# A change to a kernel

A Trainium2 kernel in raw Bass. Each change is traced through the code before it is run; then its result is given, and at the end why.

## The inputs

From the reference program:

~~~python
D_MODEL = 1024
BATCH = 1
SEQ = 256
DEPTH = 2
DEC_BATCH = 8
DEC_SEQ = 1
PAST_LEN = 1024
PAGE_SIZE = 128
N_A_LAYERS = DEPTH // 2
N_B_LAYERS = DEPTH - N_A_LAYERS
CHUNK = 128
D_SGU = 2 * D_MODEL
SGU_GROUPS = 8
SGU_GROUP_DIM = D_SGU // SGU_GROUPS
N_HEADS = 16
QK_NOPE_DIM = 128
QK_ROPE_DIM = 64
V_HEAD_DIM = 128
Q_LORA_RANK = 384
KV_LORA_RANK = 256
ROPE_THETA = 10000.0
D_FF = -(-8 * D_MODEL // (3 * 256)) * 256
ATTN_SCALE = (QK_NOPE_DIM + QK_ROPE_DIM) ** -0.5
EPS = 1e-6
Q_BLOCK = 128
kernel_name = "yoco_chunk_sgu_mla_decoder_step"
_drawn_inputs = setup_inputs
def setup_inputs(seed: int = 0) -> dict:
    key = jax.random.key(seed)
    ks = jax.random.split(key, 26)
    f32 = jnp.float32
    def w(k, shape, fan_in):
        return jax.random.normal(k, shape, f32) * fan_in ** -0.5
    def gain(k, shape):
        return 1.0 + 0.05 * jax.random.normal(k, shape, f32)
    n_pages = PAST_LEN // PAGE_SIZE
    n_used = DEC_BATCH * n_pages
    n_phys = n_used + max(1, n_used // 4)
    perm = jax.random.permutation(ks[3], n_phys)[:n_used]
    page_table = perm.reshape(DEC_BATCH, n_pages).astype(jnp.int32)
    return {
        "x_prompt": jax.random.normal(ks[0], (BATCH, SEQ, D_MODEL), f32),
        "x_sample": jax.random.normal(ks[1], (DEC_BATCH, DEC_SEQ, D_MODEL), f32),
        "cache_kv_latent": jax.random.normal(ks[2], (n_phys, PAGE_SIZE, KV_LORA_RANK), f32),
        "cache_k_rope": jax.random.normal(ks[4], (n_phys, PAGE_SIZE, QK_ROPE_DIM), f32),
        "page_table": page_table,
        "norm_mix": gain(ks[5], (DEPTH, D_MODEL)),
        "sgu_w_in": w(ks[6], (N_A_LAYERS, D_MODEL, 2 * D_SGU), D_MODEL),
        "sgu_v_norm": gain(ks[7], (N_A_LAYERS, D_SGU)),
        "sgu_w_s": 0.5 * w(ks[8], (N_A_LAYERS, SGU_GROUPS, CHUNK, CHUNK), CHUNK),
        "sgu_b_s": 1.0 + 0.1 * jax.random.normal(ks[9], (N_A_LAYERS, SGU_GROUPS, CHUNK), f32),
        "sgu_w_out": w(ks[10], (N_A_LAYERS, D_SGU, D_MODEL), D_SGU),
        "norm_ffn": gain(ks[11], (DEPTH, D_MODEL)),
        "ffn_w_in": w(ks[12], (DEPTH, D_MODEL, 2 * D_FF), D_MODEL),
        "ffn_w_out": w(ks[13], (DEPTH, D_FF, D_MODEL), D_FF),
        "kv_norm": gain(ks[14], (D_MODEL,)),
        "w_dkv": w(ks[15], (D_MODEL, KV_LORA_RANK + QK_ROPE_DIM), D_MODEL),
        "kv_latent_norm": gain(ks[16], (KV_LORA_RANK,)),
        "w_uk": w(ks[17], (KV_LORA_RANK, N_HEADS, QK_NOPE_DIM), KV_LORA_RANK),
        "w_uv": w(ks[18], (KV_LORA_RANK, N_HEADS, V_HEAD_DIM), KV_LORA_RANK),
        "w_dq": w(ks[19], (N_B_LAYERS, D_MODEL, Q_LORA_RANK), D_MODEL),
        "q_norm": gain(ks[20], (N_B_LAYERS, Q_LORA_RANK)),
        "w_uq": w(ks[21], (N_B_LAYERS, Q_LORA_RANK, N_HEADS * (QK_NOPE_DIM + QK_ROPE_DIM)), Q_LORA_RANK),
        "w_o": w(ks[22], (N_B_LAYERS, N_HEADS * V_HEAD_DIM, D_MODEL), N_HEADS * V_HEAD_DIM),
        "final_norm": gain(ks[23], (D_MODEL,)),
    }
def setup_inputs(seed=0):
    import zlib
    import numpy as np
    out = dict(_drawn_inputs(seed))
    spreads = {}
    factors = {'q_norm': 8.0}
    for name, (base, spread) in spreads.items():
        noise = np.random.default_rng([zlib.crc32(name.encode()), seed]).standard_normal(out[name].shape)
        drawn = base * np.exp(spread * noise) if base else spread * noise
        out[name] = __import__('jax').numpy.asarray(drawn.astype(out[name].dtype))
    for name, factor in factors.items():
        out[name] = (out[name] * factor).astype(out[name].dtype)
    return out
~~~

## The kernel

This version passes the check below. Parts that the changes do not touch are left out, as marked.

~~~python
from contextlib import ExitStack
import numpy as np
import concourse.bass as bass
from concourse import mybir
F32 = mybir.dt.float32
F32R = mybir.dt.float32r
I32 = mybir.dt.int32
ACT = mybir.ActivationFunctionType
ALU = mybir.AluOpType
AX = mybir.AxisListType.X
P = 128
D = 1024
NP_, NS = 256, 8
T = NP_ + NS
KD = D // P
# ... lines 16 to 20 left out
H = 16
PAIRS = H // 2
LAT, ROPE, NOPE = 256, 64, 128
KL = LAT // P
QR = 384
KQ = QR // P
# ... lines 27 to 35 left out
BLK = 8
SLAB = BLK * P
RING = 4
AHEAD = 3
BANKS = 4
FO = 3
X2_AT = 24736
# ... lines 43 to 49 stand in the diff
    _n += _chunks
SLABS = _s
NORMS = [("mix0", D, KD), ("v", DS, KS), ("ffn0", D, KD), ("mix1", D, KD), ("q", QR, KQ), ("lat", LAT, KL),
         ("ffn1", D, KD), ("final", D, KD)]
NQ = {name: q for q, (name, _, _) in enumerate(NORMS)}
ACC0 = [sum(n for _, _, n in NORMS[:q]) for q in range(len(NORMS))]
SQ0 = [sum(n for _, _, n in NORMS[:q]) for q in range(len(NORMS))]
STEPS = 2
def wait(eng, sem, c, i=0, k=0):
    if isinstance(i, int):
        if c + k * i > 0:
            eng.wait_ge(sem, c + k * i)
    else:
        eng.wait_ge(sem, i * k + c if k else c)
def build(nc, xT, w_stream, w_uv, gains, v_gain, lat_gain, q_gain, wsT, ws00_in, bs, cosT, sinT, w_ukT, pages, table,
          y_out, c_out, kr_out, v_out):
    with ExitStack() as ctx:
        def sb(name, shape, dt=F32, c=ctx):
            return c.enter_context(nc.sbuf_tensor(name, shape, dt))
        def sem(name):
            return ctx.enter_context(nc.semaphore(name))
        ps = ctx.enter_context(nc.psum_tensor("ps", [P, 8, 512], F32))
# ... lines 72 to 80 left out
        Ra, Rc, yr, total, cosb, sinb = (work[:, x, :] for x in range(6))
        sq = sb("sq", [P, 2, T])
        tt = sb("tt", [P, 3, T])
# ... lines 84 to 88 left out
        gl = sb("gl", [P, KL, 1])
# ... lines 90 to 127 left out
        ohi = sb("ohi", [P, H, T], F32R)
        olo = sb("olo", [P, H, T], F32R)
        qrhi = sb("qrhi", [P, PAIRS, T], F32R)
        qrlo = sb("qrlo", [P, PAIRS, T], F32R)
        cT = sb("cT", [P, KL, T])
        kr = sb("kr", [P, T])
        cThi = sb("cThi", [P, KL, NP_], F32R)
        cTlo = sb("cTlo", [P, KL, NP_], F32R)
        krzhi = sb("krzhi", [P, 2, NP_], F32R)
        krzlo = sb("krzlo", [P, 2, NP_], F32R)
        pg = sb("pg", [P, BUFS, PAGES, PAGE])
        qsl = sb("qsl", [P, KL, NS, H])
        qsr = sb("qsr", [P, 2, NS, H])
        qns = sb("qns", [P, H, NS])
        swap = work[:, 6, 0:P]
# ... lines 143 to 148 left out
        cqhi, vhi, pthi, khi = parts(xhi[:])
        cqlo, vlo, ptlo, klo = parts(xlo[:])
        acc = ps[:, 5, 0:T]
        Rq = tt[:, 2, :]
        pr = tt[:].rearrange("p a t -> p (a t)")[:, 0:6 * P].rearrange("p (e k) -> p e k", e=2)
# ... lines 154 to 157 left out
        qlt = flat[:, 0:4 * LAT].rearrange("p (a c) -> p a c", a=4)
        qrs = flat[:, 7 * T:7 * T + PAIRS * NS].rearrange("p (a s) -> p a s", a=PAIRS)
# ... lines 160 to 179 left out
        raw_ready = [sem(f"raw_ready{r}") for r in range(RING)]
        raw_first, hi_first, lo_first, xg_done = map(sem, ("raw_first", "hi_first", "lo_first", "xg_done"))
        h_in = [sem(f"h_in{q}") for q in range(KD // 2)]
        gains_in, sgu_in, rope_in, uk_in, uv_in, tab_in = map(
            sem, ("gains_in", "sgu_in", "rope_in", "uk_in", "uv_in", "tab_in"))
        pages_ready = [sem(f"pages_ready{r}") for r in range(BUFS)]
        v_saved, ckr_saved, y_saved = map(sem, ("v_saved", "ckr_saved", "y_saved"))
        const_done, wsm_done = map(sem, ("const_done", "wsm_done"))
        hi_ready, lo_ready, slab_used = map(sem, ("hi_ready", "lo_ready", "slab_used"))
        psum_read = sem("psum_read")
        sq_done, acc_done, sum_done, root_done, norm_step, rms_ready = map(
            sem, ("sq_done", "acc_done", "sum_done", "root_done", "norm_step", "rms_ready"))
        xhi_done, xlo_done = map(sem, ("xhi_done", "xlo_done"))
        gelu_done, wshi_done, wslo_done, vsr_done, vs_done, vt_done, vthi_done, vtlo_done = map(
            sem, ("gelu_done", "wshi_done", "wslo_done", "vsr_done", "vs_done", "vt_done", "vthi_done", "vtlo_done"))
        mix_done, mixr_done, mbs_done, gt_done, ghi_done, glo_done = map(
# ... lines 196 to 208 stand in the diff
        k_done, khi_done, klo_done, vhi_done, vlo_done = map(
            sem, ("k_done", "khi_done", "klo_done", "vhi_done", "vlo_done"))
        sc_done, max_done, nm_done, exp_done, ri_done, pn_done, pt_done, pthi_done, ptlo_done = map(
            sem, ("sc_done", "max_done", "nm_done", "exp_done", "ri_done", "pn_done", "pt_done", "pthi_done", "ptlo_done"))
        pv_done, ohi_done, olo_done = map(sem, ("pv_done", "ohi_done", "olo_done"))
        ssc_done, snm_done, sexp_done, spt_done, ptc_done, spv_done, os_done = map(
            sem, ("ssc_done", "snm_done", "sexp_done", "spt_done", "ptc_done", "spv_done", "os_done"))
        new_done, nst_done, nsn_done, cns_done, wz_done, mn_done, dd_done, ww_done, sum_step, wt_done = map(
            sem, ("new_done", "nst_done", "nsn_done", "cns_done", "wz_done", "mn_done", "dd_done", "ww_done",
                  "sum_step", "wt_done"))
        wnd_done, wtt_done, selw_done, ol_done, olc_done, olt_done, ols_done, uvs_done, ov_done, ovt_done, ohis_done, olos_done = map(
            sem, ("wnd_done", "wtt_done", "selw_done", "ol_done", "olc_done", "olt_done", "ols_done", "uvs_done", "ov_done", "ovt_done",
                  "ohis_done", "olos_done"))
        y_done, hg_done = map(sem, ("y_done", "hg_done"))
        XB = (6, 7, 4)
        X0 = {"mix0": 0, "ffn0": KD, "mix1": 2 * KD, "ffn1": 4 * KD}
        QA_S, QA_N = STAGES["qa"]
        PR_S = STAGES["pr"][0]
        WO_S = STAGES["wo"][0]
        MID = (0, 2, 3, 4, 6, 7, None, None)
        END = (1, None, None, 5, None, None, None, None)
        JOIN = 5
        def wait_query(e, x):
            if (KQ * x + KQ - 1) % BLK == BLK - 1:
                e.wait_ge(slab_used, QA_S + (KQ * x + KQ) // BLK)
            else:
# ... lines 235 to 240 stand in the diff
        @block.sync
        def _(sp):
            xk = xT.rearrange("(k p) t -> p k t", p=P)
            def load(c, i=0, k=0):
                wait(sp, lo_ready, c - RING + 1, i, k)
# ... lines 246 to 258 left out
            sp.dma_start(cosb[:], cosT).then_inc(rope_in, 16)
            sp.dma_start(sinb[:], sinT).then_inc(rope_in, 16)
            sp.dma_start(gl[:].rearrange("p k o -> p (k o)"), lat_gain).then_inc(rope_in, 16)
            sp.dma_start(gq[:].rearrange("p k o -> p (k o)"), q_gain).then_inc(rope_in, 16)
            sp.dma_start(tab[:], table).then_inc(tab_in, 16)
# ... lines 264 to 280 left out
            sp.wait_ge(slab_used, QA_S)
# ... lines 282 to 284 left out
            sp.wait_ge(ql_done, 2)
# ... lines 286 to 364 left out
        def _(act):
# ... lines 366 to 375 left out
            def table(function):
                at = next(tables)
                act.activation(idle[:, at:at + 1], one[:], function)
            def root(name, then=None):
                q = NQ[name]
                act.wait_ge(sum_done, q + 1)
                wait(act, rms_ready, q)
                act.activation(yr[:], ps[:, 4, 0:T], ACT.Abs_reciprocal_sqrt, bias=eps[:, 0:1],
                               scale=1.0 / NORMS[q][1]).then_inc(root_done, 1)
                if then:
                    table(then)
# ... lines 387 to 481 left out
            def residual(stage, name, per):
                s0, n0 = STAGES[stage]
                def chunk(m, i, k):
# ... lines 485 to 488 left out
                    wait(act, psum_read, n0 + m + 1, i, k)
# ... lines 490 to 492 left out
            def ffn_in(layer):
                s0, n0 = STAGES[f"fi{layer}"]
                A0 = KF * layer
                def pair(w, i):
# ... lines 497 to 499 left out
                    act.activation(sq[:, w % 2, :], ps[:, (n0 + 2 * w) % BANKS, 0:T], ACT.Silu).then_inc(silu_done, 1)
                    split(s0 + 2 * w + AHEAD + 1, i, 4)
                    wait(act, act_done, A0 + w + 1, i, 2)
                    act.activation(ahi[:, i * 2 + w, :], ps[:, (n0 + 2 * w + 1) % BANKS, 0:T],
                                   ACT.Copy).then_inc(ahi_done, 1)
# ... lines 505 to 519 left out
            for d in range(KQ):
                split(s0 + d + AHEAD)
                act.wait_ge(cqr_done, d + 1)
# ... lines 523 to 527 left out
            act.wait_ge(lat_done, 1)
            square(NQ["lat"], 0, ps[:, 6, 0:T])
            act.wait_ge(gqs_done, 1)
            for d in range(KQ):
                act.wait_ge(cqs_done, d + 1)
                act.activation(cqhi[:, d, :], ps[:, d, 0:T], ACT.Copy, scale=gq[:, d, :]).then_inc(cqhi_done, 1)
            act.wait_ge(lat_done, 2)
            square(NQ["lat"], 1, ps[:, 7, 0:T])
            split(s0 + 2 + AHEAD)
            def splits_up_to(c, done):
                for x in range(done, c):
                    split(x)
# ... lines 540 to 572 stand in the diff
                act.wait_ge(sc_done, 2 * p)
                act.activation(khi, key_views(4), ACT.Copy).then_inc(khi_done, 1)
            def values_high(p):
                act.wait_ge(slab_used, PR_S + p + 1)
                act.wait_ge(pv_done, p)
                act.activation(vhi, key_views(1), ACT.Copy).then_inc(vhi_done, 1)
            def exponentials(p, e):
                act.wait_ge(nm_done, 2 * p + e + 1)
                for part, (lo, hi_) in enumerate(((0, P), (P, 3 * P))):
                    act.activation(pr[:, e, lo:hi_], pr[:, e, lo:hi_], ACT.Exp, bias=nmh[:, e, part:part + 1],
                                   accum_out=rsh[:, e, part:part + 1]).then_inc(exp_done, 1)
            def turned_high(p, e):
                act.wait_ge(pt_done, 2 * p + e + 1)
                act.wait_ge(pv_done, p)
                act.activation(pthi[:, e, :], ps[:, 2 + e, 0:3 * P], ACT.Copy).then_inc(pthi_done, 1)
            def heads_high(p):
                act.wait_ge(pv_done, p + 1)
                act.activation(ohi[:, 2 * p:2 * p + 2, 0:NP_], key_views(0), ACT.Copy).then_inc(ohi_done, 1)
            def sample_exponentials(s):
                act.wait_ge(snm_done, s + 1)
                act.wait_ge(spt_done, s)
                act.activation(ps_, ps[:, 5, 0:2 * P], ACT.Exp, bias=nms[:, s:s + 1],
                               accum_out=rss[:, s:s + 1]).then_inc(sexp_done, 1)
            def sample_turned(s):
                act.wait_ge(spt_done, s + 1)
                act.wait_ge(spv_done, s)
                act.activation(pT, key_views(6)[:, :, 0:P], ACT.Copy).then_inc(ptc_done, 1)
            def sample_out(s):
# ... lines 601 to 606 stand in the diff
                    act.wait_ge(qlt_done, 1)
                    act.activation(qsl[:, 0].rearrange("p s (g j) -> p s g j", j=4),
                                   ps[:, 6, :].rearrange("p (g j s) -> p s g j", g=4, j=4)[:, 0:NS],
                                   ACT.Copy).then_inc(qsla_done, 1)
                if p and END[p - 1] is not None:
                    sample_turned(END[p - 1])
                exponentials(p, 1)
                if p == PAIRS - 1:
                    act.wait_ge(uvs_done, 1)
                    act.activation(ov, ps[:, 6, :], ACT.Copy).then_inc(ov_done, 1)
# ... lines 617 to 619 left out
                if p == JOIN + 1:
                    act.wait_ge(ol_done, 1)
                    act.activation(olt, ps[:, 7, :], ACT.Copy).then_inc(olc_done, 1)
# ... lines 623 to 628 left out
                else:
                    act.wait_ge(ovt_done, 1)
                    act.activation(ohi[:, :, NP_:T], ps[:, 4, :].rearrange("p (h s) -> p h s", h=H)[:, :, 0:NS],
                                   ACT.Copy).then_inc(ohis_done, 1)
# ... lines 633 to 636 left out
                if p == JOIN:
                    act.wait_ge(dd_done, 2)
                    act.activation(ww, dd, ACT.Exp).then_inc(ww_done, 1)
# ... lines 640 to 648 left out
        def _(dve):
            def lo_of(out, full, hi):
                return dve.tensor_tensor(out, full, hi.bitcast(F32), ALU.subtract)
            def add_square(q, m, i=0, k=0):
# ... lines 653 to 655 left out
                if isinstance(i, int) and m == 0:
                    dve.tensor_copy(acc, sq[:, 0, :]).then_inc(acc_done, 1)
                    return
                wait(dve, acc_done, ACC0[q] + m, i, k)
# ... lines 660 to 662 left out
                dve.tensor_tensor(total[:] if last else acc, acc, sq[:, m % 2, :], ALU.add).then_inc(acc_done, 1)
            def inverse_root(name, R):
                refined(NQ[name], ps[:, 4, 0:T], yr[:], R[:])
            def refined(q, square, y, R):
                dve.wait_ge(root_done, q + 1)
                n = NORMS[q][1]
                dve.scalar_tensor_tensor(out=square, in0=square, scalar=n * EPS, in1=y, op0=ALU.add,
                                         op1=ALU.mult).then_inc(norm_step, 1)
                dve.wait_ge(norm_step, STEPS * q + 1)
                dve.scalar_tensor_tensor(out=square, in0=square, scalar=-0.5 / n, in1=y, op0=ALU.mult,
                                         op1=ALU.mult).then_inc(norm_step, 1)
                dve.wait_ge(norm_step, STEPS * q + 2)
                dve.scalar_tensor_tensor(out=R, in0=square, scalar=1.5, in1=y, op0=ALU.add,
                                         op1=ALU.mult).then_inc(rms_ready, 1)
                dve.wait_ge(rms_ready, q + 1)
            def scaled(out, n, R, i=0, k=0, src=None):
                return dve.tensor_tensor(out, ps[:, n % BANKS, 0:T], R[:], ALU.mult).then_inc(psum_read, 1)
            def prepare(name, m, i=0, k=0):
                at = i * k + m if k else m
                add_square(NQ[name], m, i, k)
                if name != "final":
                    gained(name, m, at, i, k)
            def gained(name, m, at, i=0, k=0):
                per = 2 if name == "mix1" else 1
                for z, (gain, hi, lo) in enumerate(((name, xhi, xlo), ("kv", x2hi, x2lo))[:per]):
                    wait(dve, xhi_done, X0[name] + per * m + z + 1, i, per * k)
# ... lines 689 to 694 stand in the diff
                lo_of(xlo[:, m, :], ps[:, XB[m % 3], 0:T], xhi[:, m, :]).then_inc(xlo_done, 1)
            for m in range(KD):
                if m % 2 == 0:
                    dve.wait_ge(h_in[m // 2], 16)
                if m > 2:
                    dve.wait_ge(xlo_done, m - 2)
                dve.tensor_scalar(ps[:, XB[m % 3], 0:T], h[:, m, :], gn[:, G["mix0"], m, :], None,
                                  ALU.mult).then_inc(xg_done, 1)
# ... lines 703 to 746 left out
            dve.tensor_tensor(vs[:], vsr[:], Rv[:, 0:NS].unsqueeze(1).broadcast_to([P, KS, NS]),
                              ALU.mult).then_inc(vs_done, 1)
            dve.wait_ge(vs_done, 1)
            dve.tensor_tensor(vs[:], vs[:], gv[:].broadcast_to([P, KS, NS]), ALU.mult).then_inc(vs_done, 1)
            dve.wait_ge(vs_done, 2)
            by_group = lambda x: x.rearrange("p (g a) s -> p g (a s)", g=GROUPS)
            dve.tensor_tensor(by_group(mbs[:]), by_group(vs[:]), ws00[:].broadcast_to([P, GROUPS, 2 * NS]),
                              ALU.mult).then_inc(mbs_done, 1)
            dve.wait_ge(mbs_done, 1)
            dve.tensor_tensor(by_group(mbs[:]), by_group(mbs[:]), bsb[:, :, 0:1].broadcast_to([P, GROUPS, 2 * NS]),
                              ALU.add).then_inc(mbs_done, 1)
# ... lines 758 to 788 left out
            def residual(stage, name, per):
                s0, n0 = STAGES[stage]
                def chunk(m, i, k):
# ... lines 792 to 798 left out
            def ffn_in(layer):
                s0, n0 = STAGES[f"fi{layer}"]
                A0 = KF * layer
                def pair(w, i):
# ... lines 803 to 807 left out
                    dve.tensor_tensor(up, up, Ra[:], ALU.mult).then_inc(usc_done, 1)
                    wait(dve, usc_done, A0 + w + 1, i, 2)
                    wait(dve, silu_done, A0 + w + 1, i, 2)
                    dve.tensor_tensor(up, up, sq[:, w % 2, :], ALU.mult).then_inc(act_done, 1)
                    wait(dve, ahi_done, A0 + w + 1, i, 2)
                    lo_of(alo[:, i * 2 + w, :], up, ahi[:, i * 2 + w, :]).then_inc(alo_done, 1)
# ... lines 814 to 827 left out
            for e in range(2):
                other = slice(64 * (1 - e), 64 * (1 - e) + 64)
                dve.memset(krzhi[other, e, :].bitcast(F32), 0.0).then_inc(krz_done, 1)
                dve.memset(krzlo[other, e, :].bitcast(F32), 0.0).then_inc(krz_done, 1)
            dve.wait_ge(rope_in, 64)
            dve.tensor_scalar(gq[:], gq[:], SCALE, None, ALU.mult).then_inc(gqs_done, 1)
            inverse_root("mix1", Ra)
            for d in range(KQ):
                dve.wait_ge(slab_used, s0 + d + 1)
                dve.tensor_tensor(ps[:, d, 0:T], ps[:, d, 0:T], Ra[:], ALU.mult).then_inc(cqr_done, 1)
                add_square(NQ["q"], d)
            s0, n0 = STAGES["kv"]
            def latent(e):
                dve.wait_ge(slab_used, s0 + e + 1)
                c = ps[:, 6 + e, 0:T]
                dve.tensor_tensor(c, c, Ra, ALU.mult).then_inc(lat_done, 1)
            latent(0)
            inverse_root("q", Rq)
            def normed(d):
                dve.tensor_tensor(ps[:, d, 0:T], ps[:, d, 0:T], Rq, ALU.mult).then_inc(cqs_done, 1)
            def normed_low(d):
                dve.wait_ge(cqs_done, d + 1)
                dve.wait_ge(cqhi_done, d + 1)
                dve.scalar_tensor_tensor(out=cqlo[:, d, :], in0=ps[:, d, 0:T], scalar=gq[:, d, :],
                                         in1=cqhi[:, d, :].bitcast(F32), op0=ALU.mult,
                                         op1=ALU.subtract).then_inc(cqlo_done, 1)
# ... lines 854 to 861 left out
            for e in range(KL):
                add_square(NQ["lat"], e)
            kp = ps[:, 3, 0:T]
            dve.wait_ge(slab_used, s0 + 3)
            dve.tensor_tensor(kp, kp, Ra, ALU.mult).then_inc(krs_done, 1)
            dve.wait_ge(krs_done, 1)
            dve.wait_ge(cqlo_done, KQ)
            dve.tensor_tensor(Ra, kp, sinb, ALU.mult).then_inc(krsin_done, 1)
# ... lines 870 to 941 stand in the diff
                lo_of(vlo, key_views(1), vhi).then_inc(vlo_done, 1)
            def maximum(p, e):
                dve.wait_ge(sc_done, 2 * p + e + 1)
                if p:
                    dve.wait_ge(pt_done, 2 * p + e - 1)
                for part, (lo, hi_) in enumerate(((0, P), (P, 3 * P))):
                    dve.tensor_tensor_reduce(out=pr[:, e, lo:hi_], in0=ps[:, 2 + e, lo:hi_], in1=mask[:, lo:hi_], scale=1.0,
                                             scalar=NEG, op0=ALU.add, op1=ALU.max,
                                             accum_out=mxh[:, e, part:part + 1]).then_inc(max_done, 1)
                dve.wait_ge(max_done, 2 * (2 * p + e) + 2)
                dve.tensor_scalar(nmh[:, e, :], mxh[:, e, :], -1.0, None, ALU.mult).then_inc(nm_done, 1)
            def normal(p, e):
# ... lines 954 to 956 left out
                for part, (lo, hi_) in enumerate(((0, P), (P, 3 * P))):
                    dve.tensor_scalar(pr[:, e, lo:hi_], pr[:, e, lo:hi_], rih[:, e, part:part + 1], None,
                                      ALU.mult).then_inc(pn_done, 1)
            def turned_low(p, e):
                dve.wait_ge(pthi_done, 2 * p + e + 1)
                dve.wait_ge(pv_done, p)
                lo_of(ptlo[:, e, :], ps[:, 2 + e, 0:3 * P], pthi[:, e, :]).then_inc(ptlo_done, 1)
            def heads_low(p):
                dve.wait_ge(ohi_done, p + 1)
                lo_of(olo[:, 2 * p:2 * p + 2, 0:NP_], key_views(0), ohi[:, 2 * p:2 * p + 2, 0:NP_]).then_inc(olo_done, 1)
# ... lines 967 to 970 left out
            def differences():
# ... lines 972 to 975 left out
                dve.tensor_tensor(nst, ps[0:NS, 5, 0:P].rearrange("p (s h) -> p s h", s=NS), off_diag[:],
                                  ALU.add).then_inc(nst_done, 1)
# ... lines 978 to 987 left out
            def weights():
                dve.wait_ge(ww_done, 1)
                dve.tensor_tensor(lw, sums, ww[:, 0:4, :], ALU.mult).then_inc(sum_step, 1)
                dve.wait_ge(sum_step, 1)
                dve.tensor_reduce(l4, lw.rearrange("p j h -> p h j"), AX, ALU.add).then_inc(sum_step, 1)
                dve.wait_ge(sum_step, 2)
                dve.tensor_tensor(ll, l4, ww[:, 4, :], ALU.add).then_inc(sum_step, 1)
# ... lines 995 to 998 left out
                dve.tensor_tensor(wt[:, :, 0:H], ww[:, 0:4, :], rr.unsqueeze(1).broadcast_to([NS, 4, H]),
                                  ALU.mult).then_inc(wt_done, 1)
                dve.tensor_tensor(wn, ww[:, 4, :], rr, ALU.mult).then_inc(sum_step, 1)
                dve.wait_ge(sum_step, 5)
                dve.tensor_tensor(wnd, on_diag[:], wn.unsqueeze(1).broadcast_to([NS, NS, H]), ALU.mult).then_inc(wnd_done, 1)
            def spread():
                dve.wait_ge(wtt_done, 1)
# ... lines 1006 to 1012 stand in the diff
                maximum(p, 0)
                maximum(p, 1)
                if p == 0:
                    dve.wait_ge(qlt_done, 2)
                    dve.tensor_copy(qsl[:, 1].rearrange("p s (g j) -> p s g j", j=4),
# ... lines 1018 to 1029 left out
                else:
                    dve.wait_ge(ohis_done, 1)
                    lo_of(olo[:, :, NP_:T], ps[:, 4, :].rearrange("p (h s) -> p h s", h=H)[:, :, 0:NS],
                          ohi[:, :, NP_:T]).then_inc(olos_done, 1)
                if p == JOIN:
                    differences()
                if p == JOIN + 1:
                    dve.wait_ge(olt_done, 1)
                    dve.tensor_copy(ols, ps[:, 5, :].rearrange("p (c s k) -> p c k s", c=KL, s=NS)[:, :, 0:H]).then_inc(
# ... lines 1039 to 1046 left out
            for m in range(0, KD, 2):
                dve.wait_ge(hg_done, m + 2)
                dve.tensor_tensor(h[:, m:m + 2, :], h[:, m:m + 2, :], Ra[:].unsqueeze(1).broadcast_to([P, 2, T]),
                                  ALU.mult).then_inc(y_done, 2)
        @block.tensor
        def _(pe):
# ... lines 1053 to 1056 left out
            def main(c, n, blocks, rhs, i=0, ks=0, kn=0, ready=None, part=None, bank_free=True, bank=None):
                if bank_free and (not part or part[0] == 0):
                    wait(pe, psum_read, n - BANKS + 1, i, kn)
# ... lines 1060 to 1070 left out
            def norm_sum(name):
                q = NQ[name]
                wait(pe, rms_ready, q)
                pe.wait_ge(acc_done, ACC0[q] + NORMS[q][2])
# ... lines 1075 to 1180 left out
            for d in range(KQ):
# ... lines 1182 to 1184 left out
            s0, n0 = STAGES["kv"]
            for e in range(3):
                main(s0 + e, n0 + e, KD, lambda b: (x2hi[:, b, :], x2lo[:, b, :]),
                     ready=x_ready("mix1", 2, 1) if e == 0 else None, bank_free=False, bank=(6, 7, 3)[e])
                if e == 0:
                    norm_sum("q")
            def query_chunk(p, z):
# ... lines 1192 to 1203 stand in the diff
                    if j == 0:
                        pe.wait_ge(lo_ready, s + 1)
                    if x == 0:
                        pe.wait_ge(cqlo_done, b + 1)
                    w = slice(j * P, j * P + P)
                    last = passes(ps[:, z, 0:T], whi[:, s % RING, w], wlo[:, s % RING, w],
                                  cqhi[:, b, :], cqlo[:, b, :], b == 0, b == KQ - 1)
                    if j == BLK - 1:
                        last.then_inc(slab_used, 1)
                    elif b == KQ - 1:
# ... lines 1214 to 1238 stand in the diff
                if p:
                    pe.wait_ge(klo_done, p)
                for c in range(KL):
                    w = slice((KL * e + c) * P, (KL * e + c + 1) * P)
                    last = passes(ps[:, 4, e * NP_:(e + 1) * NP_], whi[:, s, w], wlo[:, s, w], cThi[:, c, :],
                                  cTlo[:, c, :], c == 0, c == KL - 1)
# ... lines 1245 to 1259 left out
            def scores(p):
                pe.wait_ge(klo_done, p + 1)
                if p:
                    pe.wait_ge(ptlo_done, 2 * p)
                for e in range(2):
# ... lines 1265 to 1271 left out
                    last.then_inc(sc_done, 1)
# ... lines 1273 to 1277 left out
            def attend(p):
# ... lines 1279 to 1281 left out
                for e in range(2):
                    pe.wait_ge(ptlo_done, 2 * p + e + 1)
                    w = slice(e * P, e * P + P)
                    passes(ps[:, 0, e * NP_:(e + 1) * NP_], vhi[:, 0, w], vlo[:, 0, w], pthi[:, e, 0:NP_],
                           ptlo[:, e, 0:NP_], True, False)
                    last = passes(ps[:, 0, e * NP_ + P:(e + 1) * NP_], vhi[:, 1, w], vlo[:, 1, w],
                                  pthi[:, e, NP_:3 * P], ptlo[:, e, NP_:3 * P], False, True)
# ... lines 1289 to 1295 stand in the diff
                        last = pe.matmul(ps[32 * j:32 * j + NS, 6 + g // 2, g % 2 * LAT:(g % 2 + 1) * LAT],
                                         qns[:, 4 * g + j, :], ukT[:, 4 * g + j, :], start=True, stop=True)
                    if g % 2:
                        last.then_inc(ql_done, 1)
            def turn_sample_queries():
                pe.wait_ge(qla_done, 1)
                pe.wait_ge(qlb_done, 1)
                for c in range(KL):
                    for g in range(4):
                        last = pe.transpose(ps[:, 6 + c, g * P:(g + 1) * P], qlt[:, g, c * P:(c + 1) * P], ident[:])
                    last.then_inc(qlt_done, 1)
            def sample_scores(s):
                b = s % BUFS
                pe.wait_ge(pages_ready[b], 16 * PAGES * (s // BUFS + 1))
                if s == 0:
                    pe.wait_ge(qsla_done, 1)
                    pe.wait_ge(qslb_done, 1)
                    pe.wait_ge(qsr_done, 6)
# ... lines 1314 to 1378 left out
            def sample_heads():
# ... lines 1380 to 1382 left out
                for g in range(4):
                    for c in range(KL):
                        for j in range(4):
                            hd = 4 * g + j
                            last = pe.matmul(ps[32 * j:32 * j + NS, 6, g * P:(g + 1) * P], ols[:, c, hd, :],
                                             uvraw[:, KL * hd + c, :], start=c == 0, stop=c == KL - 1)
                last.then_inc(uvs_done, 1)
            def turn_sample_heads():
                pe.wait_ge(klo_done, PAIRS)
                pe.wait_ge(ov_done, 1)
# ... lines 1393 to 1404 stand in the diff
                if p == 0:
                    turn_sample_queries()
                if p and END[p - 1] is not None:
                    turn_probs(END[p - 1])
                if p == JOIN + 1:
                    turn_weights()
                if p == PAIRS - 1:
# ... lines 1412 to 1437 left out
            out_product("wo", 2, KS, lambda b: (ohi[:, b, :], olo[:, b, :]), lambda b: pe.wait_ge(olo_done, b // 2 + 1))
            ffn(1)
            q = NQ["final"]
            pe.wait_ge(rms_ready, q)
            pe.wait_ge(acc_done, ACC0[q] + KD - 1)
            pe.matmul(ps[:, 4, 0:T], ones[:], total[:], start=True, stop=False)
            pe.wait_ge(sq_done, SQ0[q] + KD)
            pe.matmul(ps[:, 4, 0:T], ones[:], sq[:, (KD - 1) % 2, :], start=False, stop=True).then_inc(sum_done, 1)
# ... lines 1446 to 1452 left out
def kernel(**inputs):
# ... lines 1454 to 1456 left out
    f32 = np.float32
    w_in = x["sgu_w_in"][0]
    parts = [_slabs(w_in[:, DS:], 1), _slabs(w_in[:, :DS], 1), _slabs(x["sgu_w_out"][0], 2)]
    def ffn(layer):
        w = x["ffn_w_in"][layer]
        both = np.stack([_slabs(w[:, :FF], 1), _slabs(w[:, FF:], 1)], axis=1)
        return [both.reshape(-1, P, SLAB), _slabs(x["ffn_w_out"][layer], FO)]
    parts += ffn(0)
    parts.append(_slabs(x["w_dq"][0], 1))
    parts.append(_slabs(np.concatenate([x["w_dkv"], x["w_dkv"][:, LAT:]], axis=1), 1))
    w_uq = x["w_uq"][0].reshape(KQ, P, H, NOPE + ROPE)
# ... lines 1468 to 1475 stand in the diff
        a, b = 2 * p, 2 * p + 1
        slab = np.concatenate([uk[a], uk[b], np.stack([uv[a, 0], uv[b, 0], uv[a, 1], uv[b, 1]])])
        parts.append(slab.transpose(1, 0, 2).reshape(1, P, SLAB))
    parts.append(_slabs(x["w_o"][0], 2))
    parts += ffn(1)
    w_stream = np.concatenate(parts, axis=0)
    assert w_stream.shape[0] == SLABS
    rows = lambda g: np.ascontiguousarray(g.reshape(-1, P).T)
    gains = np.stack([x["norm_mix"][0], x["norm_mix"][1], x["norm_ffn"][0], x["norm_ffn"][1], x["kv_norm"],
                      x["final_norm"]])
    pos = np.concatenate([np.arange(NP_, dtype=f32), np.full(NS, PAST, f32)])
# ... lines 1487 to 1522 left out
~~~

## The check

Each version is built for the chip and then run in the instruction-level simulator with its race detector on. The run must end, and the outputs must be finite and agree with the reference within bounds. A version can fail by a data race, a semaphore race, a deadlock, NaN or inf, wrong values, a read of memory that it has not written, or a refusal by the build. The simulator fills memory that was never written with NaN and refuses most reads of bytes that still belong to an earlier tile.

## Change 1, to the kernel above

~~~diff
--- before.py
+++ after.py
@@ -43,7 +43,7 @@
 STAGES = {}
 _s = _n = 0
 for _name, _chunks, _slabs in (("v", KS, KS), ("u", KS, KS), ("so", KD, 2 * KD), ("fi0", 0, 2 * KF),
-                               ("fo0", KD, FO * KD), ("dq", KQ, KQ), ("kv", 3, 3), ("qa", 3 * PAIRS, 3 * PAIRS * KQ // BLK), ("pr", 0, PAIRS),
+                               ("fo0", KD, FO * KD), ("dq", KQ, KQ), ("kv", 3, 3), ("qa", 0, 3 * PAIRS * KQ // BLK), ("pr", 0, PAIRS),
                                ("wo", KD, 2 * KD), ("fi1", 0, 2 * KF), ("fo1", KD, FO * KD)):
     STAGES[_name] = (_s, _n)
     _s += _slabs
@@ -196,13 +196,13 @@
             sem, ("mix_done", "mixr_done", "mbs_done", "gt_done", "ghi_done", "glo_done"))
         mbc_done, gsc_done, usc_done = map(sem, ("mbc_done", "gsc_done", "usc_done"))
         silu_done, act_done, ahi_done, alo_done = map(sem, ("silu_done", "act_done", "ahi_done", "alo_done"))
-        swap_done, cqr_done, lat_done, cqs_done, cqhi_done, cqlo_done, krs_done, krsin_done, krswap_done, kr_done, krz_done, krhi_done, krlo_done = map(
-            sem, ("swap_done", "cqr_done", "lat_done", "cqs_done", "cqhi_done", "cqlo_done", "krs_done", "krsin_done", "krswap_done", "kr_done", "krz_done", "krhi_done",
+        swap_done, cqr_done, lat_done, cqs_done, cqhi_done, cqlo_done, krs_done, krsin_done, krswap_done, krsum_done, kr_done, krz_done, krhi_done, krlo_done = map(
+            sem, ("swap_done", "cqr_done", "lat_done", "cqs_done", "cqhi_done", "cqlo_done", "krs_done", "krsin_done", "krswap_done", "krsum_done", "kr_done", "krz_done", "krhi_done",
                   "krlo_done"))
         gqs_done, c_done, ct_done, cthi_done, ctlo_done, zero_done = map(
             sem, ("gqs_done", "c_done", "ct_done", "cthi_done", "ctlo_done", "zero_done"))
-        q_done, qnhi_done, rope_cos, rope_sin, rope_swap, qr_done, qrhi_done = map(
-            sem, ("q_done", "qnhi_done", "rope_cos", "rope_sin", "rope_swap", "qr_done", "qrhi_done"))
+        q_done, qnhi_done, qlow_done, rope_cos, rope_sin, rope_swap, qr_done, qrhi_done, qrlo_done = map(
+            sem, ("q_done", "qnhi_done", "qlow_done", "rope_cos", "rope_sin", "rope_swap", "qr_done", "qrhi_done", "qrlo_done"))
         qns_done, qrs_done, qsr_done, ql_done, qla_done, qlb_done, qlt_done, qsla_done, qslb_done = map(
             sem, ("qns_done", "qrs_done", "qsr_done", "ql_done", "qla_done", "qlb_done", "qlt_done", "qsla_done",
                   "qslb_done"))
@@ -235,6 +235,8 @@
                 e.wait_ge(q_done, x + 1 - (x + 1) // BLK)
         def kr_ready(e):
             e.wait_ge(kr_done, 1)
+        def turned_bank(p):
+            return ps[:, 5 if p % 2 else 3, 0:T]
         def key_views(bank):
             return ps[:, bank, :].rearrange("p (b k) -> p b k", b=2)
         block = ctx.enter_context(nc.Block())
@@ -540,33 +542,36 @@
                 return max(c, done)
             def turned_queries(p):
                 act.wait_ge(qr_done, p + 1)
-                act.activation(qrhi[:, p, :], ps[:, 3, 0:T], ACT.Copy).then_inc(qrhi_done, 1)
+                act.activation(qrhi[:, p, :], turned_bank(p), ACT.Copy).then_inc(qrhi_done, 1)
             def queries(p, done):
-                for x in range(3 * p, 3 * p + 3):
+                done = splits_up_to(QA_S + KQ * 3 * p // BLK + AHEAD + 1, done)
+                for e in range(2):
+                    x = 3 * p + 1 + e
                     done = splits_up_to(QA_S + KQ * x // BLK + AHEAD + 1, done)
-                    if x % 3 < 2:
-                        wait_query(act, x)
-                        act.activation(ohi[:, 2 * p + x % 3, :], ps[:, x % 3, 0:T],
-                                       ACT.Copy).then_inc(qnhi_done, 1)
-                    if x % 3 == 0 and p:
-                        turned_queries(p - 1)
+                    wait_query(act, x)
+                    act.activation(qns[:, 2 * p + e, :], ps[:, 1 + e, NP_:T], ACT.Copy).then_inc(qns_done, 1)
+                    act.activation(ohi[:, 2 * p + e, :], ps[:, 1 + e, 0:T], ACT.Copy).then_inc(qnhi_done, 1)
                 return done
             done = queries(0, QA_S + AHEAD)
-            root("lat", ACT.Exp)
-            done = queries(1, done)
-            act.wait_ge(c_done, KL)
-            act.activation(cThi[:], ps[:, 6:8, 0:NP_], ACT.Copy).then_inc(cthi_done, 1)
-            act.activation(cT[:], ps[:, 6:8, 0:T], ACT.Copy).then_inc(ct_done, 1)
-            done = queries(2, done)
-            kr_ready(act)
+            root("lat")
+            act.wait_ge(krsum_done, 1)
             act.wait_ge(krz_done, 4)
             for e in range(2):
-                act.activation(krzhi[64 * e:64 * e + 64, e, :], kr[64 * e:64 * e + 64, 0:NP_],
+                act.activation(krzhi[64 * e:64 * e + 64, e, :], ps[64 * e:64 * e + 64, 5, 0:NP_],
                                ACT.Copy).then_inc(krhi_done, 1)
-            for p in range(3, PAIRS):
-                done = queries(p, done)
-            act.wait_ge(ql_done, 1)
-            act.activation(qlt[:, 0:2, :], key_views(6), ACT.Copy).then_inc(qla_done, 1)
+            act.activation(kr[:], ps[:, 5, 0:T], ACT.Copy).then_inc(kr_done, 1)
+            done = queries(1, done)
+            table(ACT.Exp)
+            for g in range(1, PAIRS // 2):
+                turned_queries(2 * g - 2)
+                turned_queries(2 * g - 1)
+                done = queries(2 * g, done)
+                if g == 1:
+                    act.wait_ge(c_done, KL)
+                    act.activation(cThi[:], ps[:, 6:8, 0:NP_], ACT.Copy).then_inc(cthi_done, 1)
+                    act.activation(cT[:], ps[:, 6:8, 0:T], ACT.Copy).then_inc(ct_done, 1)
+                done = queries(2 * g + 1, done)
+            turned_queries(PAIRS - 2)
             turned_queries(PAIRS - 1)
             def keys_high(p):
                 act.wait_ge(k_done, p + 1)
@@ -601,6 +606,8 @@
                 act.wait_ge(spv_done, s + 1)
                 act.activation(os_[:, s, :], ps[:, 7, 0:LAT], ACT.Copy).then_inc(os_done, 1)
             keys_high(0)
+            act.wait_ge(ql_done, 1)
+            act.activation(qlt[:, 0:2, :], key_views(6), ACT.Copy).then_inc(qla_done, 1)
             for p in range(PAIRS):
                 exponentials(p, 0)
                 if p == 0:
@@ -689,6 +696,7 @@
                     dve.scalar_tensor_tensor(out=lo[:, at, :], in0=h[:, at, :], scalar=gn[:, G[gain], at, :],
                                              in1=hi[:, at, :].bitcast(F32), op0=ALU.mult,
                                              op1=ALU.subtract).then_inc(xlo_done, 1)
+            dve.memset(ps[:, 5:8, T:512], 0.0).then_inc(zero_done, 1)
             dve.wait_ge(gains_in, 16)
             def first_low(m):
                 dve.wait_ge(xhi_done, m + 1)
@@ -870,72 +878,89 @@
             dve.tensor_tensor(tt[:, 0, :], kp, cosb, ALU.mult).then_inc(psum_read, KQ + 3)
             def keys_turned():
                 dve.wait_ge(krswap_done, 1)
-                dve.tensor_tensor(kr[:], ps[:, 5, 0:T], tt[:, 0, :], ALU.add).then_inc(kr_done, 1)
+                dve.wait_ge(psum_read, QA_N)
+                dve.tensor_tensor(ps[:, 5, 0:T], ps[:, 5, 0:T], tt[:, 0, :], ALU.add).then_inc(krsum_done, 1)
+            def keys_turned_low():
+                dve.wait_ge(krsum_done, 1)
+                kr_ready(dve)
+                for e in range(2):
+                    dve.wait_ge(krhi_done, e + 1)
+                    lo_of(krzlo[64 * e:64 * e + 64, e, :], ps[64 * e:64 * e + 64, 5, 0:NP_],
+                          krzhi[64 * e:64 * e + 64, e, :]).then_inc(krlo_done, 1)
+            def latents():
+                dve.wait_ge(rms_ready, NQ["lat"] + 1)
+                for c in range(KL):
+                    chunk = ps[:, 6 + c, 0:T]
+                    dve.scalar_tensor_tensor(out=chunk, in0=chunk, scalar=gl[:, c, :], in1=Rc, op0=ALU.mult,
+                                             op1=ALU.mult).then_inc(c_done, 1)
+            def latents_low():
+                dve.wait_ge(cthi_done, 1)
+                dve.wait_ge(ct_done, 1)
+                dve.wait_ge(c_done, KL)
+                lo_of(cTlo[:], ps[:, 6:8, 0:NP_], cThi[:]).then_inc(ctlo_done, 1)
+            def query_rope(p):
+                wait_query(dve, 3 * p)
+                if p > 1:
+                    dve.wait_ge(rope_swap, p - 1)
+                    dve.wait_ge(qr_done, p - 1)
+                dve.tensor_tensor(tt[:, 1 + p % 2, :], ps[:, 0, 0:T], sinb, ALU.mult).then_inc(rope_sin, 1)
+                dve.tensor_tensor(sq[:, p % 2, :], ps[:, 0, 0:T], cosb, ALU.mult).then_inc(rope_cos, 1)
             def query_low(p, e):
                 dve.wait_ge(qnhi_done, 2 * p + e + 1)
-                lo_of(olo[:, 2 * p + e, :], ps[:, e, 0:T], ohi[:, 2 * p + e, :]).then_inc(psum_read, 1)
+                lo_of(olo[:, 2 * p + e, :], ps[:, 1 + e, 0:T], ohi[:, 2 * p + e, :]).then_inc(qlow_done, 1)
             def query_turned(p):
-                turned = ps[:, 3, 0:T]
                 dve.wait_ge(rope_cos, p + 1)
                 dve.wait_ge(rope_swap, p + 1)
-                dve.tensor_tensor(turned, turned, sq[:, p % 2, :], ALU.add).then_inc(qr_done, 1)
+                dve.tensor_tensor(turned_bank(p), turned_bank(p), sq[:, p % 2, :], ALU.add).then_inc(qr_done, 1)
+            def query_turned_low(p):
                 dve.wait_ge(qrhi_done, p + 1)
-                lo_of(qrlo[:, p, :], turned, qrhi[:, p, :]).then_inc(psum_read, 1)
-            def queries(p):
-                query_low(p, 0)
-                if p:
-                    query_turned(p - 1)
-                query_low(p, 1)
-                if p == PAIRS - 1:
-                    dve.wait_ge(psum_read, QA_N + 3 * p + 2)
-                    dve.tensor_tensor(qns[:], ohi[:, :, NP_:T].bitcast(F32), olo[:, :, NP_:T].bitcast(F32),
-                                      ALU.add).then_inc(qns_done, 1)
-                plain = ps[:, 2, 0:T]
-                wait_query(dve, 3 * p + 2)
-                dve.tensor_tensor(tt[:, 1 + p % 2, :], plain, sinb, ALU.mult).then_inc(rope_sin, 1)
-                dve.tensor_tensor(sq[:, p % 2, :], plain, cosb, ALU.mult).then_inc(rope_cos, 1)
-            queries(0)
+                lo_of(qrlo[:, p, :], turned_bank(p), qrhi[:, p, :]).then_inc(qrlo_done, 1)
+            query_rope(0)
+            query_low(0, 0)
+            query_low(0, 1)
+            keys_turned()
             inverse_root("lat", Rc)
-            for c in range(KL):
-                chunk = ps[:, 6 + c, 0:T]
-                dve.scalar_tensor_tensor(out=chunk, in0=chunk, scalar=gl[:, c, :], in1=Rc, op0=ALU.mult,
-                                         op1=ALU.mult).then_inc(c_done, 1)
-            queries(1)
-            keys_turned()
-            dve.wait_ge(cthi_done, 1)
-            dve.wait_ge(ct_done, 1)
-            dve.wait_ge(c_done, KL)
-            lo_of(cTlo[:], ps[:, 6:8, 0:NP_], cThi[:]).then_inc(ctlo_done, 1)
-            queries(2)
-            for e in range(2):
-                dve.wait_ge(krhi_done, e + 1)
-                lo_of(krzlo[64 * e:64 * e + 64, e, :], kr[64 * e:64 * e + 64, 0:NP_],
-                      krzhi[64 * e:64 * e + 64, e, :]).then_inc(krlo_done, 1)
-            queries(3)
-            dve.wait_ge(ct_done, 1)
-            dve.wait_ge(ctlo_done, 1)
-            dve.wait_ge(acc_done, ACC0[NQ["lat"]] + KL)
-            dve.memset(ps[:, 5:8, :], 0.0).then_inc(zero_done, 1)
-            queries(4)
-            dve.memset(qsr[ROPE:P, 0], 0.0).then_inc(qsr_done, 1)
-            dve.memset(qsr[0:ROPE, 1], 0.0).then_inc(qsr_done, 1)
-            for p in range(5, PAIRS):
-                queries(p)
+            keys_turned_low()
+            query_rope(1)
+            query_low(1, 0)
+            query_low(1, 1)
+            for g in range(1, PAIRS // 2):
+                query_turned(2 * g - 2)
+                query_turned(2 * g - 1)
+                query_rope(2 * g)
+                query_turned_low(2 * g - 2)
+                query_turned_low(2 * g - 1)
+                if g == 1:
+                    latents()
+                query_low(2 * g, 0)
+                query_low(2 * g, 1)
+                query_rope(2 * g + 1)
+                query_low(2 * g + 1, 0)
+                if g == 1:
+                    latents_low()
+                if g == 2:
+                    dve.memset(qsr[ROPE:P, 0], 0.0).then_inc(qsr_done, 1)
+                    dve.memset(qsr[0:ROPE, 1], 0.0).then_inc(qsr_done, 1)
+                query_low(2 * g + 1, 1)
+            for p in (PAIRS - 2, PAIRS - 1):
+                query_turned(p)
+            for p in (PAIRS - 2, PAIRS - 1):
+                query_turned_low(p)
+            def keys_low(p):
+                dve.wait_ge(khi_done, p + 1)
+                dve.wait_ge(sc_done, 2 * p)
+                lo_of(klo, key_views(4), khi).then_inc(klo_done, 1)
+            keys_low(0)
+            dve.wait_ge(qrlo_done, PAIRS)
+            dve.tensor_tensor(qrs, qrhi[:, :, NP_:T].bitcast(F32), qrlo[:, :, NP_:T].bitcast(F32),
+                              ALU.add).then_inc(qrs_done, 1)
             dve.wait_ge(ql_done, 2)
             dve.tensor_copy(qlt[:, 2:4, :], key_views(7)).then_inc(qlb_done, 1)
-            query_turned(PAIRS - 1)
-            dve.wait_ge(psum_read, QA_N + 3 * PAIRS)
-            dve.tensor_tensor(qrs, qrhi[:, :, NP_:T].bitcast(F32), qrlo[:, :, NP_:T].bitcast(F32),
-                              ALU.add).then_inc(qrs_done, 1)
             dve.wait_ge(qrs_done, 1)
             for z in range(2):
                 for e in range(2):
                     dve.tensor_copy(qsr[64 * z:64 * z + 64, z].rearrange("p s (a e) -> p a s e", e=2)[:, :, :, e],
                                     qrs[64 * e:64 * e + 64]).then_inc(qsr_done, 1)
-            def keys_low(p):
-                dve.wait_ge(khi_done, p + 1)
-                dve.wait_ge(sc_done, 2 * p)
-                lo_of(klo, key_views(4), khi).then_inc(klo_done, 1)
             def values_low(p):
                 dve.wait_ge(vhi_done, p + 1)
                 dve.wait_ge(pv_done, p)
@@ -1006,7 +1031,6 @@
                 dve.tensor_tensor(selw, strips[:].unsqueeze(1).broadcast_to([P, NS, H]),
                                   ps[:, 5, 3 * P:3 * P + NS].unsqueeze(2).broadcast_to([P, NS, H]),
                                   ALU.mult).then_inc(selw_done, 1)
-            keys_low(0)
             for p in range(PAIRS):
                 if p == JOIN + 1:
                     weights()
@@ -1192,12 +1216,10 @@
                 x = 3 * p + z
                 if p == 0:
                     pe.wait_ge(cqlo_done, z + 1)
-                elif z == 2:
+                elif z == 0:
                     pe.wait_ge(rope_cos, p)
-                elif z == 1:
-                    pe.wait_ge(psum_read, QA_N + (3 * p - 1 if p > 1 else 2))
                 else:
-                    pe.wait_ge(psum_read, QA_N + (3 * p - 3 if p > 1 else 1))
+                    pe.wait_ge(qlow_done, 2 * p - 2 + z)
                 for b in range(KQ):
                     at = KQ * x + b
                     s, j = QA_S + at // BLK, at % BLK
@@ -1214,25 +1236,31 @@
                         last.then_inc(q_done, 1)
             def query_swap(p):
                 pe.wait_ge(rope_sin, p + 1)
-                pe.wait_ge(psum_read, QA_N + (3 * p + 1 if p else 0))
-                pe.matmul(ps[:, 3, 0:T], swap, tt[:, 1 + p % 2, :], start=True,
-                          stop=True).then_inc(rope_swap, 1)
+                if p == 0:
+                    pe.wait_ge(psum_read, QA_N)
+                elif p == 1:
+                    pe.wait_ge(krlo_done, 2)
+                    kr_ready(pe)
+                else:
+                    pe.wait_ge(qrlo_done, p - 1)
+                pe.matmul(turned_bank(p), swap, tt[:, 1 + p % 2, :], start=True, stop=True).then_inc(rope_swap, 1)
             def queries(p):
-                query_chunk(p, 0)
-                if p:
-                    query_swap(p - 1)
-                query_chunk(p, 1)
-                query_chunk(p, 2)
+                for z in range(3):
+                    query_chunk(p, z)
             queries(0)
             pe.wait_ge(cqs_done, KQ)
             norm_sum("lat")
-            queries(1)
             pe.wait_ge(krsin_done, 1)
-            pe.wait_ge(acc_done, ACC0[NQ["lat"]] + KL)
             pe.wait_ge(swap_done, 4)
             pe.matmul(ps[:, 5, 0:T], swap, Ra, start=True, stop=True).then_inc(krswap_done, 1)
-            for p in range(2, PAIRS):
+            queries(1)
+            for p in range(2, PAIRS, 2):
+                query_swap(p - 2)
+                query_swap(p - 1)
                 queries(p)
+                queries(p + 1)
+            query_swap(PAIRS - 2)
+            query_swap(PAIRS - 1)
             def keys(p, e):
                 s = (PR_S + p) % RING
                 pe.wait_ge(lo_ready, PR_S + p + 1)
@@ -1289,7 +1317,9 @@
                 last.then_inc(pv_done, 1)
             def sample_queries():
                 pe.wait_ge(zero_done, 1)
-                pe.wait_ge(qns_done, 1)
+                pe.wait_ge(ct_done, 1)
+                pe.wait_ge(ctlo_done, 1)
+                pe.wait_ge(qns_done, H)
                 pe.wait_ge(uk_in, 16)
                 for g in range(4):
                     for j in range(4):
@@ -1393,12 +1423,12 @@
                 for g in range(4):
                     last = pe.transpose(ps[:, 4, g * P:(g + 1) * P], ov[:, g * P:(g + 1) * P], ident[:])
                 last.then_inc(ovt_done, 1)
-            sample_queries()
-            query_swap(PAIRS - 1)
             pe.wait_ge(ctlo_done, 1)
             for e in range(2):
                 keys(0, e)
-            pe.wait_ge(psum_read, QA_N + 3 * PAIRS)
+            sample_queries()
+            pe.wait_ge(qlow_done, 2 * PAIRS)
+            pe.wait_ge(qrlo_done, PAIRS)
             pe.wait_ge(krlo_done, 2)
             for p in range(PAIRS):
                 scores(p)
@@ -1468,8 +1498,8 @@
     blocks = []
     for p in range(PAIRS):
         a, b = 2 * p, 2 * p + 1
+        blocks.append(np.concatenate([w_uq[:, :, a, NOPE:], w_uq[:, :, b, NOPE:]], axis=-1))
         blocks += [w_uq[:, :, a, :NOPE], w_uq[:, :, b, :NOPE]]
-        blocks.append(np.concatenate([w_uq[:, :, a, NOPE:], w_uq[:, :, b, NOPE:]], axis=-1))
     parts.append(np.concatenate(blocks).reshape(-1, BLK, P, P).transpose(0, 2, 1, 3).reshape(-1, P, SLAB))
     uk, uv = (x[w].reshape(KL, P, H, P).transpose(2, 0, 1, 3) for w in ("w_uk", "w_uv"))
     for p in range(PAIRS):
~~~

### Trace

1. Hunks in order.
- `STAGES`: "qa" chunk count goes 24 → 0.
- Semaphores `krsum_done`, `qlow_done`, `qrlo_done` are added.
- `turned_bank(p)`: bank 3 for even p, bank 5 for odd p.
- ACT `queries`: writes `qns` and `ohi` from banks 1 and 2; `krzhi` and `kr` come from bank 5; `table(ACT.Exp)` moves.
- ACT `qlt` copy moves after `keys_high(0)`.
- DVE: an early memset of `ps[:, 5:8, T:512]` replaces the late full one.
- DVE: query, key and latent order is rewritten; `keys_low(0)` moves up.
- PE: chunk waits, `query_swap`, loop order, and `sample_queries` after `keys(0, e)`.
- Host: the rope block goes first in each triple.

2. Counts. Do later users of `psum_read` still line up? The 24 removed increments match 24 removed chunks; 24 mod 4 = 0, so "wo" starts on the same bank as before. The last increment before "wo" is `then_inc(psum_read, KQ + 3)`, which reaches QA_N, now also the n0 of "wo". `qns_done` now gives 2 per pair, 16 in all, and PE waits `H` = 16.

3. Host order. Blocks are rope, a, b per pair; PE z = 0, 1, 2 writes banks 0, 1, 2. DVE rope reads bank 0 and waits x = 3p; ACT reads bank 1+e and waits x = 3p+1+e. `wait_query` depends only on x; the slab branch is at x = 7, 15, 23 (3x+2 ≡ 7 mod 8), where PE increments `slab_used`. Consistent.

4. Bank reuse, 0 to 2. Chunk (p,0) waits `rope_cos` p. The sine product reads bank 0 too and PE may not have waited `rope_sin`. The cosine product is issued after it on DVE, whose next op starts after the pipe empties, per the Trainium skill's VectorE page; with no wait between them an unheld op may start earlier, but both are reads streaming bank 0 in queue order. The earlier code used the same form on bank 3 (`krsin_done` then `psum_read`), with `query_swap(0)` waiting only the latter. Chunk (p,1) waits `qlow_done` 2p-1, which is `query_low(p-1, 0)`; chunk (p,2) waits 2p. Pair 0 waits `cqlo_done` z+1. The ACT copy to `qns` precedes the `ohi` copy on ACT's FIFO, and DVE waits `qnhi_done` for the second.

5. Bank 5 for the keys. Was the removed `acc_done` wait before the key swap needed? `acc` is bank 5. `norm_sum("lat")` now stands just ahead and has `pe.wait_ge(acc_done, ACC0[q] + NORMS[q][2])`, the same number. DVE adds after `krswap_done` and `psum_read` QA_N, so `tt[:, 0, :]` is complete. ACT waits `krsum_done`, reads twice for `krzhi`, then for `kr`. `keys_turned_low` waits `kr_ready` and `krhi_done`, so ACT and DVE do not meet in the bank. `query_swap(1)` waits `krlo_done` 2 and `kr_done`.

6. Swap buffers. p = 0: bank 3, waits `psum_read` QA_N, after the last `kp` read. p = 2 waits `qrlo_done` 1, p = 3 waits 2, p = 7 waits 6: each is the low split of p-2 in the same bank. `query_rope(p)` rewrites `tt[:, 1 + p % 2]` and `sq[:, p % 2]` after `rope_swap` p-1 and `qr_done` p-1, meaning pair p-2. For p = 1, `tt[:, 2]` is `Rq`, whose last readers are the earlier `normed` ops on DVE, covered by the `cqs_done` waits in `normed_low`; the lat squares in `sq` are covered by the `acc_done` wait in `add_square` and by the lat root's `root_done`.

7. Deadlock, first trips. PE: queries(0), lat sum, key swap, queries(1), swaps 0 and 1, queries(2). The lat sum needs `rms_ready` 5, given by `inverse_root("q", Rq)`. DVE: rope 0, lows 0, `keys_turned` (needs the key swap, which does not need the lat root), then the lat root, which ACT issues after queries(0). ACT then waits `krsum_done`, already due. DVE `keys_turned_low` needs only ACT. No circle.

8. Group g = 1. DVE turned 0, 1 need swaps 0, 1; swap 1 needs `krlo_done` and `rope_sin` 2, both earlier. ACT copies turned 0, 1, then splits and queries(2). DVE rope 2 needs chunk 6. `query_turned_low` needs ACT's copies. `latents` precedes `query_low(2, 0)`; ACT waits `c_done` after queries(2), then supplies `cthi_done` and `ct_done` before queries(3). DVE reaches `latents_low` after `query_low(3, 0)`, which needs queries(3) e = 0 on ACT, already past those. Group 3 ends with swaps 6, 7 and matching turned work on both engines.

9. Slabs. For x, ACT splits through QA_S + 3x//8 + 3, whose ring slot needs slab QA_S + 3x//8 - 1 used, hence chunks before x only. While ACT sits in `turned_queries(2g-1)`, chunk 6g-1 ends in slab QA_S + (18g-1)//8, already split.

10. Does `keys(0, e)` before `sample_queries` hang on SP's `sp.wait_ge(ql_done, 2)`, whose neighbouring loads are left out? PR_S = QA_S + 9. At x = 22 the old ACT had to split through QA_S + 11 = PR_S + 2 before head 15's query, itself needed for `ql_done`. Since that version ends, those slabs load ahead of SP's wait. `keys(0)` needs slab PR_S only.

11. Tail. ACT `keys_high(0)` waits `k_done`, then `ql_done` 1; DVE `keys_low(0)` waits `khi_done`, then waits `ql_done` 2. PE issues keys, then sample queries, without waiting on `klo_done` first. Bank 4's lat sum was last read before `ctlo_done`, which PE waits. Scores need `qlow_done` 16 and `qrlo_done` 8, freeing banks 1, 2, 3, 5; bank 0's cosine read precedes `qr_done` 8 on DVE. `khi` and `cqhi` are both cut from `xhi`, but `k_done` follows every query chunk.

12. Zeros. `key_views(6)` reads all 128 partitions and 512 columns, while the matmuls write rows 32j..32j+7. Is any byte unwritten or unsafe? Columns 264..511 are zeroed at the start, by DVE ahead of its first `xg_done`. Columns 0..263 of banks 6 and 7 hold latents on all partitions, finite. After the transposes, foreign rows land in columns s ≥ 8 of each 32, dropped by `[:, 0:NS]`. Banks 6, 7 are safe to overwrite: `ct_done` and `ctlo_done`.

13. Bank 5. Unwritten rows in `ps[:, 5, 0:2 * P]` now hold rotated queries where zeros stood. The exponent bias is `nms`; its max and the score rows are left out. The values are finite, and in the old kernel those rows already gave nonzero exponentials (exp 0 = 1), so later steps had to drop them. A row-wise maximum keeps them at most 1, though that line is unseen.

14. Other placements. `qlt` covers flat columns 0..1023; if `flat` is `work`, that is Ra to `total`, all finished by `ql_done`. `qrs` at 7T clears `swap` in row 6; the row's other users are left out. `table(ACT.Exp)` still follows the lat root and precedes the exponentials. The new `lo_of` operands have one PSUM and one SBUF input starting on matching partitions, legal for DVE.

15. Weighing. Each removed wait has a replacement. The riskiest new access is the odd turned query in bank 5, closed by `pe.wait_ge(krlo_done, 2)` with `kr_ready(pe)`, then by `qrlo_done`; stale rows in bank 5 are the residual doubt. The forecast is a pass.

Verdict before the run: it passes the check (chance of passing: 83 in 100).

### Result

The version passed the check. It also gave the right result on a Trainium2 chip.

## Why change 1 passed

A near version failed with a data race:

~~~text
RaceCondition: Single-core race (core 0)
WRITE(ps) without proper synchronization with prior op WRITE(ps) which is DVE instruction #1, but this WRITE is only synchronized with DVE instructions through #0.
Prior Instruction I-2968 : DVE Memset out=[dt.float32@ps_set+2560:[[4096, 128], [1, 1536]]] mode=Const constant=0  update:S[zero_done]++1
[cut]
~~~

From that version to this one:

~~~diff
--- before.py
+++ after.py
@@ -697,5 +697,5 @@
                                              in1=hi[:, at, :].bitcast(F32), op0=ALU.mult,
                                              op1=ALU.subtract).then_inc(xlo_done, 1)
-            dve.memset(ps[:, 5:8, :], 0.0).then_inc(zero_done, 1)
+            dve.memset(ps[:, 5:8, T:512], 0.0).then_inc(zero_done, 1)
             dve.wait_ge(gains_in, 16)
             def first_low(m):
@@ -879,7 +879,9 @@
             def keys_turned():
                 dve.wait_ge(krswap_done, 1)
+                dve.wait_ge(psum_read, QA_N)
                 dve.tensor_tensor(ps[:, 5, 0:T], ps[:, 5, 0:T], tt[:, 0, :], ALU.add).then_inc(krsum_done, 1)
             def keys_turned_low():
                 dve.wait_ge(krsum_done, 1)
+                kr_ready(dve)
                 for e in range(2):
                     dve.wait_ge(krhi_done, e + 1)
@@ -899,4 +901,7 @@
             def query_rope(p):
                 wait_query(dve, 3 * p)
+                if p > 1:
+                    dve.wait_ge(rope_swap, p - 1)
+                    dve.wait_ge(qr_done, p - 1)
                 dve.tensor_tensor(tt[:, 1 + p % 2, :], ps[:, 0, 0:T], sinb, ALU.mult).then_inc(rope_sin, 1)
                 dve.tensor_tensor(sq[:, p % 2, :], ps[:, 0, 0:T], cosb, ALU.mult).then_inc(rope_cos, 1)
~~~

The place most easily broken is the zero fill moved to the front of the DVE queue. The passing line is `dve.memset(ps[:, 5:8, T:512], 0.0)`. It touches columns 264 to 511 of banks 5 to 7. The next printed DVE writes, `dve.tensor_scalar(ps[:, XB[m % 3], 0:T], ...)` with `XB = (6, 7, 4)`, touch columns 0 to 263. No byte is shared, so no wait is needed between them. The later matmuls that fill the upper columns of banks 6 and 7 come after `pe.wait_ge(zero_done, 1)`.

The near version cleared `ps[:, 5:8, :]`. Its message names that memset: offset 2560 = 5 * 512, count 1536 = 3 * 512. It says that a later WRITE to `ps` was ordered only through DVE instruction #0, while the memset is #1. The second instruction is cut. It is likely the first `xg_done` write into bank 6, which waits for `gains_in` and `h_in` but not for `zero_done`.

The rule comes from the message: an overlapping later DVE write needs synchronization with the earlier DVE one. In the old kernel the late memset stood behind `ct_done`, `ctlo_done` and `acc_done`. The other two hunks add waits elsewhere; the effect of leaving them out is not run.

The trace in hindsight. The forecast was right. Step 12 came nearest: it has columns 264..511 zeroed "ahead of its first `xg_done`", but it asks about unwritten bytes and overwriting the latents. It never says that the memset and the first `0:T` writes are disjoint, which is what the near version broke. Step 15 named another access, bank 5 for odd pairs, whose waits do hold. Steps 13 and 14 rested partly on left-out lines: the `nms` maximum, what `flat` is, and other users of the `swap` row. The pass settles the step 13 doubt about stale rows for these inputs, in the simulator and, by the separate chip result, on the chip.

To carry over. When a PSUM clear is moved to the start of a kernel and loses the waits in front of it, compare its exact columns with every next read or write of those banks on the same engine, and look for either a wait or an explicit drain that covers the clear, or disjoint ranges; another engine's access, read or write, to the same bank and quadrant has to be ordered behind the clear whatever its columns.
